# A change to a kernel

A Trainium2 kernel in Tile. Each change is traced through the code before it is run; then its result is given, and at the end why.

## The inputs

From the reference program:

~~~python
D_MODEL = 2048
BATCH = 1
SEQ = 128
DEPTH = 1
DEC_BATCH = 1
DEC_SEQ = 256
PAST_LEN = 128
GRID_W = 64
GLA_HEADS = 4
GLA_DK = 128
GLA_DV = 256
GLA_KEY_WIDTH = GLA_HEADS * GLA_DK
GLA_VAL_WIDTH = GLA_HEADS * GLA_DV
GLA_RANK = 16
GLA_TAU = 16.0
FOURIER_GROUPS = 4
FOURIER_GROUP_DIM = 256
FOURIER_WIDTH = FOURIER_GROUPS * FOURIER_GROUP_DIM
IN_COLS = 2 * GLA_KEY_WIDTH + 2 * GLA_VAL_WIDTH + 2 * GLA_RANK + FOURIER_WIDTH
FFN_HIDDEN = ((8 * D_MODEL + 3 * 256 - 1) // (3 * 256)) * 256
N_MOD = 6
EPS = 1e-6
kernel_name = "hybrid_gla_fnet_diffusion_step"
_drawn_inputs = setup_inputs
def setup_inputs(seed: int = 0) -> dict:
    key = jax.random.key(seed)
    ks = jax.random.split(key, 32)
    f32 = jnp.float32
    nrm = lambda i, shape, s: (jax.random.normal(ks[i], shape, f32) * s)
    gain = lambda i, shape: 1.0 + 0.05 * jax.random.normal(ks[i], shape, f32)
    st_shape = (DEC_BATCH, DEPTH, GLA_HEADS, GLA_DK, GLA_DV)
    return {
        'x_prompt': nrm(0, (BATCH, SEQ, D_MODEL), 1.0),
        'x_sample': nrm(1, (DEC_BATCH, DEC_SEQ, D_MODEL), 1.0),
        'state_gla_fwd': nrm(2, st_shape, 1.0),
        'state_gla_bwd': nrm(3, st_shape, 1.0),
        'c': nrm(4, (DEC_BATCH, D_MODEL), 1.0),
        'c_ctx': nrm(5, (D_MODEL,), 1.0),
        'w_ada': nrm(6, (DEPTH, D_MODEL, N_MOD * D_MODEL), D_MODEL ** -0.5),
        'b_ada': nrm(7, (DEPTH, N_MOD * D_MODEL), 0.02),
        'norm_pre_mix': gain(8, (DEPTH, D_MODEL)),
        'norm_post_mix': gain(9, (DEPTH, D_MODEL)),
        'norm_pre_ffn': gain(10, (DEPTH, D_MODEL)),
        'norm_post_ffn': gain(11, (DEPTH, D_MODEL)),
        'w_in': nrm(12, (DEPTH, D_MODEL, IN_COLS), D_MODEL ** -0.5),
        'w_a2_fwd': nrm(13, (DEPTH, GLA_RANK, GLA_KEY_WIDTH), GLA_RANK ** -0.5),
        'b_a_fwd': nrm(14, (DEPTH, GLA_KEY_WIDTH), 0.1),
        'w_a2_bwd': nrm(15, (DEPTH, GLA_RANK, GLA_KEY_WIDTH), GLA_RANK ** -0.5),
        'b_a_bwd': nrm(16, (DEPTH, GLA_KEY_WIDTH), 0.1),
        'gla_out_norm': gain(17, (DEPTH, GLA_HEADS, GLA_DV)),
        'w_br_gla': nrm(18, (DEPTH, GLA_VAL_WIDTH, D_MODEL), GLA_VAL_WIDTH ** -0.5),
        'w_br_four': nrm(19, (DEPTH, FOURIER_WIDTH, D_MODEL), FOURIER_WIDTH ** -0.5),
        'w_gate': nrm(20, (DEPTH, D_MODEL, 2 * D_MODEL), D_MODEL ** -0.5),
        'b_gate': nrm(21, (DEPTH, 2 * D_MODEL), 0.02),
        'w_out': nrm(22, (DEPTH, D_MODEL, D_MODEL), D_MODEL ** -0.5),
        'w_ffn_gate': nrm(23, (DEPTH, D_MODEL, FFN_HIDDEN), D_MODEL ** -0.5),
        'w_ffn_up': nrm(24, (DEPTH, D_MODEL, FFN_HIDDEN), D_MODEL ** -0.5),
        'w_ffn_down': nrm(25, (DEPTH, FFN_HIDDEN, D_MODEL), FFN_HIDDEN ** -0.5),
    }
def setup_inputs(seed=0):
    import zlib
    import numpy as np
    out = dict(_drawn_inputs(seed))
    spreads = {}
    factors = {'state_gla_fwd': 6.813, 'state_gla_bwd': 6.951, 'gla_out_norm': 3.031, 'b_gate': 8.0}
    for name, (base, spread) in spreads.items():
        noise = np.random.default_rng([zlib.crc32(name.encode()), seed]).standard_normal(out[name].shape)
        drawn = base * np.exp(spread * noise) if base else spread * noise
        out[name] = __import__('jax').numpy.asarray(drawn.astype(out[name].dtype))
    for name, factor in factors.items():
        out[name] = (out[name] * factor).astype(out[name].dtype)
    return out
~~~

## The kernel

This version passes the check below. Parts that the changes do not touch are left out, as marked.

~~~python
import math
from contextlib import ExitStack
import numpy as np
import concourse.bass as bass
import concourse.tile as tile
from concourse import mybir
from concourse._compat import with_exitstack
from concourse.masks import make_identity
F32 = mybir.dt.float32
F32R = mybir.dt.float32r
U32 = mybir.dt.uint32
AF = mybir.ActivationFunctionType
ALU = mybir.AluOpType
PSUM = bass.MemoryType.PSUM
DRAM = bass.MemoryType.DRAM
ENG = mybir.EngineType
P = 128
D = 2048
KT = D // P
TC = 128
TL = 256
T = TC + TL
CH = 64
NH = 4
DK = 128
DV = 256
TAU = 16.0
EPS = 1e-6
FF = 5632
FT = FF // P
FC = 4
# ... lines 32 to 38 stand in the diff
C_SELS = 640
C_SELR = C_SELS + 2
C_COEF = C_SELR + 64
C_SEL3 = C_COEF + 2
HC, HL = TC // 2 + 1, TL // 2 + 1
HT = HC + HL
C_CE = C_SEL3 + 96
C_CS = C_CE + 4 * 129
C_OD = C_CS + 2 * P
C_CT = C_OD + 4 * 129
NC = C_CT + 2 * (HT + HL)
def _constants():
# ... lines 51 to 74 left out
    for g in range(4):
        at = C_CE + 129 * g
        c[:, at : at + P] = np.roll(ce[:, :P], 32 * g, axis=1)
        c[:, at + P] = ce[:, P]
# ... lines 79 to 82 left out
    places = [[(0, n) for n in range(HC)] + [(1, n) for n in range(HL)]]
    places.append([(0, n) for n in range(1, HC - 1)] + [(1, n) for n in range(1, HL - 1)])
    for m, wave in enumerate((np.cos, np.sin)):
        for r_, (seg, n) in enumerate(places[m]):
            N, first = ((TC, 0), (TL, HC))[seg]
# ... lines 88 to 90 left out
            at = C_CT + m * (HT + HL) + (first if r_ < P else HT)
            c[r_ % P, at : at + N // 2 + 1] = v
    return c
@with_exitstack
def tile_step(ctx: ExitStack, tc: tile.TileContext, a, o):
    nc = tc.nc
    PE, ACT, DVE, POOL, SP = nc.tensor, nc.scalar, nc.vector, nc.gpsimd, nc.sync
    ctx.enter_context(nc.allow_non_contiguous_dma(reason="small column loads"))
    const = ctx.enter_context(tc.tile_pool(name="const", bufs=1))
    actp = ctx.enter_context(tc.tile_pool(name="actp", bufs=1))
    wp = ctx.enter_context(tc.tile_pool(name="wp", bufs=4))
    dram = ctx.enter_context(tc.tile_pool(name="dram", bufs=1, space=DRAM))
# ... lines 103 to 105 left out
    POOL.memset(spad, 0.0)
    eps_t = const.tile([P, 1], F32, name="eps_t")
    ones = const.tile([P, P], F32, name="ones")
    POOL.memset(eps_t, EPS)
    POOL.memset(ones, 1.0)
# ... lines 111 to 122 left out
    ctx.enter_context(tc.manual_schedule(engines={ENG.PE, ENG.Activation, ENG.DVE, ENG.Pool}))
    segs = ((0, TC, 0), (TC, T, 1))
    def alloc_A():
        return tuple(actp.tile([P, KT, T], F32R, tag=f"A_{n}", name=f"A_{n}") for n in ("hi", "lo"))
    def alloc_r(t, name):
        return tuple(actp.tile([P, 8, T], F32R, tag=f"{t}_{n}", name=f"{name}_{n}") for n in ("hi", "lo"))
    def halves(t):
        tl = [actp.tile([P, 8, T], F32, tag=f"{t}_{n}", name=f"{t}{n}") for n in ("hi", "lo")]
        return lambda k: tl[k // 8][:, k % 8, :], tl
# ... lines 132 to 157 stand in the diff
        if b == "o":
            srcs += two(a["w_in"], 8 + i)
        elif b == "b":
            folded.add(len(srcs))
            srcs.append(a["w_br_four"][i])
        else:
            srcs.append(a["w_br_gla"][i])
    for i in range(KT):
        srcs += two(a["w_out"], i)
    HEAD = 3
# ... lines 168 to 170 left out
    first = [two(a["w_" + kind], j) for kind, _, j in ffn_order[:HEAD]]
    srcs += [f[g] for g in range(2) for f in first]
    for kind, _, j in ffn_order[HEAD:]:
        srcs += two(a["w_" + kind], j)
    srcs = iter(enumerate(srcs))
    raws, ready = [], []
    spare_raws, depth = [], [0]
    def load(raw=None):
        n, src = next(srcs, (0, None))
        if src is not None:
            spare = spare_raws.pop() if raw is None and spare_raws else None
            if spare:
                raw = spare.tile([P, G], F32, tag="raw3", name="raw3", bufs=3)
            elif raw is None:
# ... lines 185 to 187 left out
            raws.append((raw, 1 if n in folded else 2 if n in across else 0, spare))
    fold_in = []
    def fold(raw):
        ws = fold_in[0].tile([P, 2, 4, P], F32, tag="ws", name="ws")
        w = raw.rearrange("p (g i c) -> p i g c", g=4, i=2)
        DVE.tensor_add(ws[:, 0], w[:, 0], w[:, 1])
        DVE.tensor_sub(ws[:, 1], w[:, 1], w[:, 0])
        return ws.rearrange("p i g c -> p (i g c)")
# ... lines 196 to 198 left out
    wq = const.tile([P, KT, 4], F32, name="wq")
    def fold_across(raw):
        x, y = raw.rearrange("p (g i x) -> i p g x", g=2, i=2)
        DVE.tensor_sub(y, x, y)
        DVE.scalar_tensor_tensor(x, x, 2.0, y, op0=ALU.mult, op1=ALU.subtract)
        n, h = divmod(next(crossed), 2)
        ACT.copy(
            wq[:, 2 * n : 2 * n + 2, 2 * h : 2 * h + 2],
            raw.rearrange("p (g i k c) -> p i c k g", g=2, i=2, k=2)[:, 1, 0],
        )
    def split(at=None, eng=DVE, hold=False, defer=None):
        if raws:
            raw, pairs, spare = raws.pop(0)
            if spare and depth[0] > 2:
                spare_raws.append(spare)
            if pairs == 2:
                fold_across(raw)
            while low_due:
                low_due.pop()()
            hi, lo = (
                p.tile([P, G], F32R, tag=t, name=n, bufs=b)
                for n, (p, t, b) in zip(("whi", "wlo"), at or ((wp, "whi", 4), (wp, "wlo", 4)))
# ... lines 221 to 223 left out
            def rest():
                ACT.copy(hi, raw)
                sub = lambda: eng.tensor_sub(lo, raw, hi.bitcast(F32))
                sub() if defer is None else defer.append(sub)
                ready.append((hi, lo))
            if pairs == 2:
                ACT.copy(hi, raw)
                low_due.append(lambda: (DVE.tensor_sub(lo, raw, hi.bitcast(F32)), ready.append((hi, lo))))
            elif pairs and hold:
                half_done.append(rest)
            else:
                rest()
    def settle():
        if half_done:
            half_done.pop()()
    def push(at=None, eng=DVE, hold=False):
        if not depth[0]:
            load()
        while len(raws) < depth[0]:
            load()
        split(at, eng, hold)
    def take():
        return ready.pop(0)
    def grab(hold=False):
        w = take()
        push(hold=hold)
        return w
    def step(side):
        if side is not None:
            next(side, None)
    def gemm(dst, w, x, kts, n=P, n0=0, k0=0, first=True, last=True):
        for k in range(kts):
            for j, (wi, xi) in enumerate(((0, 0), (0, 1), (1, 0))):
                PE.matmul(
                    dst, w[wi][:, k * n + n0 : k * n + n0 + P], x[xi][:, k0 + k, :],
                    start=first and k == 0 and j == 0, stop=last and k == kts - 1 and j == 2,
                )
    def products(w, todo, by_tile=False):
        order = [(x, y) for x in ((0, 1),) for y in todo] if by_tile else [((0,), y) for y in todo] + [((1,), y) for y in todo]
        for ws, (dst, stat, mov, first, last) in order:
            for w_ in ws:
                for m in range(2):
                    for x_ in range(2 - w_):
                        PE.matmul(
                            dst, stat[x_][m], mov(w[w_], m),
                            start=first and w_ == m == x_ == 0, stop=last and w_ == m == 1,
# ... lines 270 to 272 left out
    def proj(pool, x, dst, side=None):
        p = pool.tile([P, T], F32, tag="mm", name="pmm")
        for g in range(2):
            gemm(p, grab(), x, 8, k0=8 * g, first=g == 0, last=g == 1)
            if g:
                dst(p)
            step(side)
    def paced(gen, rate):
        due = 0.0
        while True:
            due += rate[0]
            while due >= 1.0:
                due -= 1.0
                if next(gen, 1) is not None:
                    return
            yield
    def split_act(hi, lo, src):
        ACT.copy(hi, src)
        DVE.tensor_sub(lo, src, hi.bitcast(F32))
# ... lines 292 to 299 left out
        for _ in range(n):
            PE.matmul(dst, ones, spad.rearrange("p a b -> p (a b)")[:, 0:T], start=True, stop=True)
    def rsqrt(dst, src, scale):
        ACT.activation(dst, src, AF.Sqrt, bias=eps_t[:, 0:1], scale=scale)
        DVE.reciprocal(dst, dst)
    def rows(pool, dst, r, bufs=2):
# ... lines 306 to 308 left out
        PE.matmul(dst, ones, dg, start=True, stop=True)
    hT = alloc_A()
    psm = ctx.enter_context(tc.tile_pool(name="psm", bufs=3, space=PSUM))
    pss = ctx.enter_context(tc.tile_pool(name="pss", bufs=5, space=PSUM))
    with ExitStack() as s:
        pa = s.enter_context(tc.tile_pool(name="pa", bufs=1))
        pb = s.enter_context(tc.tile_pool(name="pb", bufs=2))
# ... lines 316 to 355 left out
        scr = actp.tile([P, 8, T], F32, tag="B_lo", name="scr")
        pv = [psm.tile([P, 512], F32, tag="mm", name="pv") for _ in range(3)]
        pv += [pss.tile([P, 512], F32, tag="side", name="pv") for _ in range(3)]
        pgm = pss.tile([P, 512], F32, tag="side", name="pgm")
        pgv, pmod = pgm[:, 0:256], pgm[:, 256:512]
        px = pss.tile([P, T], F32, tag="side", name="px")
        def gemv(kb, ks=range(KT)):
# ... lines 363 to 371 left out
        def vprod(kb, w, parts, ts=range(3)):
# ... lines 373 to 378 left out
            for j, t, g in order:
                x_, w_ = js[j]
# ... lines 381 to 386 left out
        def flush(acc, first, dst=None, bank=px):
# ... lines 388 to 391 left out
        def xprod(u, kb, w, bank=px):
            def mm():
                for j, (x_, w_) in enumerate(passes(w)):
                    PE.matmul(bank, w_[:, u * P : (u + 1) * P], hT[x_][:, kb, :], start=j == 0, stop=j == 2)
            return mm, lambda dst=None: flush(xacc[u], kb == 0, dst, bank)
        def lrprod(kb):
            def mm():
# ... lines 399 to 402 left out
            return mm, lambda dst=None: flush(lracc, kb == 0, dst)
# ... lines 404 to 430 left out
        for kb in range(KT):
# ... lines 432 to 439 left out
            todo = []
            if kb > 4 and kb % 4 == 2:
                todo.append(lrprod(kb - 6))
            both = kb > 2
            if both:
                xs = [xprod(u, kb - 1, prev[1], bank) for u, bank in enumerate((px, pgm[:, 0:T]))]
            elif kb:
                todo += [xprod(u, kb - 1, prev[1]) for u in range(XU)]
            todo += [None] * (4 - len(todo))
            flushes = [t[1] if t else lambda: None for t in todo]
            def pe_x(n):
                if todo[n]:
                    todo[n][0]()
# ... lines 453 to 457 left out
            DVE.tensor_mul(xr, xn(kb), rstd if kb else px)
# ... lines 459 to 461 left out
            if kb:
                ev = pb.tile([P, 256], F32, tag="ev", name="ev")
                ACT.copy(ev, pgv)
# ... lines 465 to 470 left out
            if kb == 0:
                for _ in range(6):
                    PE.matmul(pv[5][:, 0:P], ones, ones, start=True, stop=True)
            pe_x(1)
            pm = pb.tile([P, 2, 2], F32, tag="pm", name="pm", bufs=2)
            DVE.tensor_reduce(
                pm, pmod.rearrange("p (m q r) -> p m r q", m=2, q=4)[:, :, 0:2, :], axis=mybir.AxisListType.X, op=ALU.add,
            )
            DVE.tensor_scalar(
                mods[:, 1, kb, :], pm[:, 1, :], bsc1[:, 0, kb : kb + 1], norms[:, 0, kb : kb + 1],
                op0=ALU.add, op1=ALU.mult,
            )
            DVE.tensor_scalar_add(mods[:, 0, kb, :], pm[:, 0, :], cols[:, 0, kb : kb + 1])
            for lo, hi, c in segs:
# ... lines 485 to 488 left out
                if kb == 0:
                    ACT.activation(
                        hT[0][:, kb, lo:hi], xr[:, lo:hi], AF.Identity,
# ... lines 492 to 494 left out
            if kb:
                split_act(hT[0][:, kb, :], hT[1][:, kb, :], hf)
            else:
                ACT.copy(rstd, px)
                DVE.tensor_sub(hT[1][:, kb, :], hf, hT[0][:, kb, :].bitcast(F32))
# ... lines 500 to 504 left out
            if both:
                for mm, _ in xs:
                    mm()
                for _, fl in reversed(xs):
# ... lines 509 to 516 left out
        qk = actp.tile([P, 8, T], F32, tag="C_hi", name="qk")
        lrmm, lrflush = lrprod(KT - 4)
        lrmm()
        lrflush(qk[:, 7, :])
        push()
        vr = [actp.tile([P, 3, 1024], F32R, tag=t, name="vr") for t in ("B_hi", "B_lo")]
        for t in range(3):
            vprod(KT - 1, prev[0], range(3), (t,))
            if t < XU:
                mm, fl = xprod(t, KT - 1, prev[1])
                mm()
                fl(qk[:, t, :])
            for g in range(2):
                cs = slice(512 * g, 512 * g + 512)
                split_act(vr[0][:, t, cs], vr[1][:, t, cs], pv[2 * t + g])
            if t:
                push()
    adap = ctx.enter_context(tc.tile_pool(name="adap", bufs=1))
    def ada_tail(pr, m, half):
        ev = adap.tile([P, 256], F32, tag="adev", name="adev")
        ACT.copy(ev, pr)
        yield
        pt = pss.tile([P, 2, P], F32, tag="side", name="ptm")
        for b in range(2):
            PE.transpose(pt[:, b, :], ev[:, b * P : (b + 1) * P], ident)
        src = pt.rearrange("p b (j r) -> p j b r", r=32)
        mh = mods[:, m, 8 * half : 8 * half + 8, :]
        for c in range(2):
            DVE.tensor_copy(mh[:, :, c].rearrange("p (j b) -> p j b", b=2), src[:, :, :, c])
        bc = lambda v: v[:, 8 * half : 8 * half + 8].unsqueeze(2).to_broadcast([P, 8, 2])
        DVE.tensor_add(mh, mh, bc(bsc1[:, 1, :] if m == 4 else cols[:, m, :]))
        w1 = {2: 1, 4: 2, 5: 3}.get(m)
        if w1 is not None:
            DVE.tensor_mul(mh, mh, bc(norms[:, w1, :]))
    def ada_rest(todo):
        for m, half in todo:
            acc = adap.tile([P, 2, 1024], F32, tag="adacc", name="adacc")
            for k in range(KT):
                w = adap.tile([P, 1024], F32, tag="adaw", name="adaw", bufs=2)
                SP.dma_start(w, a["w_ada"][m - 2, half, k])
                for c in range(2):
                    if k == 0:
                        DVE.tensor_scalar_mul(acc[:, c, :], w, spad[:, k, c : c + 1])
                    else:
                        DVE.scalar_tensor_tensor(
                            acc[:, c, :], w, spad[:, k, c : c + 1], acc[:, c, :], op0=ALU.mult, op1=ALU.add,
                        )
                yield
            yield
            pr = pss.tile([P, 256], F32, tag="side", name="pr")
            for c in range(2):
                for j in range(4):
                    PE.matmul(
                        pr[32 * j : 32 * j + 32, :], selr[:, 32 * c : 32 * c + 32],
                        acc[:, c, j * 256 : (j + 1) * 256], start=c == 0, stop=c == 1,
# ... lines 572 to 592 stand in the diff
        DVE.tensor_add(t, *(x[:, k : k + 2, :].bitcast(F32) for x in hT))
        ACT.copy(r[:, :, 0 : HC + 1 : HC], t[:, :, 0 : TC + 1 : TC])
        for lo, n, e in ((0, TC, 0), (TC, TL, HC)):
            h, o = n // 2, HT + (0 if lo == 0 else HC - 2)
# ... lines 597 to 610 stand in the diff
        cg = actp.tile([P, 8 * T], F32R, tag="C_lo", name="cg")
        tri, a2, lr = cg[:, 0:512], cg[0:98, 768:1792], cg[0:98, 7 * T : 8 * T]
        part = pg.tile([P, 512], F32R, name="a2part")
        raw3 = [pg.tile([P, 768], F32, tag=t, name="raw3") for t in ("la", "lah", "lal")]
        SP.dma_start(raw3[0][:, 0:640], a["consts"][:, 0:640])
        SP.dma_start(raw3[0][:, 640:736], a["consts"][:, C_SEL3 : C_SEL3 + 96])
        for c in range(2):
# ... lines 618 to 621 left out
        mask = pg.tile([P, 2, CH], U32, name="mask")
        ss = pg.tile([P, 3, 4], F32, name="ss")
# ... lines 624 to 627 left out
        def gla():
            def split2(tags, src):
                out = [pg.tile([P, src.shape[1], src.shape[2]], F32R, tag=t, name="part") for t in tags]
                split_act(*out, src)
                return out
            def mm3(dst, w, x, first, last):
                for j, (wi, xi) in enumerate(((0, 0), (0, 1), (1, 0))):
                    PE.matmul(dst, w[wi], x[xi], start=first and j == 0, stop=last and j == 2)
            for h in range(NH):
                vh = [[v[:, t, h * DV : (h + 1) * DV] for v in vr] for t in range(3)]
                kr = pss.tile([P, 3, P], F32, tag="side", name="kr")
                for t in range(3):
                    PE.transpose(kr[:, t, :], kT[:, h, t * P : (t + 1) * P], ident)
                krs = pg.tile([P, 3, P], F32, tag="krs", name="krs")
                ACT.copy(krs, kr)
                att = pg.tile([P, 3, P], F32, tag="att", name="att")
                POOL.memset(att, 0.0)
                s0 = []
                for d in range(2):
                    s0.append(pg.tile([P, 1, DV], F32, tag=f"s0{d}", name="s0"))
                    SP.dma_start(s0[d], a["s0"][d, h])
                yield
                qin, kin, kcr, kout, dec = [], [], [], [], []
                z = [pss.tile([P, n, 2, P], F32, tag="side", name="z") for n in (2, 1)]
# ... lines 652 to 656 left out
                yield
                la = pg.tile([P, 3, 2, P], F32, tag="la", name="la")
                lap = [la[:, 0:2], la[:, 2:3]]
                for n in range(2):
                    ACT.activation(lap[n], z[n], AF.Abs)
                ACT.activation(la, la, AF.Exp, scale=-1.0)
                ACT.activation(la, la, AF.Ln, bias=1.0)
                for n in range(2):
                    DVE.scalar_tensor_tensor(lap[n], z[n], 0.0, lap[n], op0=ALU.min, op1=ALU.subtract)
                lah, lal = (pg.tile([P, 3, 2, P], F32R, tag=t, name=t) for t in ("lah", "lal"))
                split_act(lah, lal, la)
                yield
                if h == 0:
                    yield
                    yield
                for d in range(2):
                    bT = pss.tile([P, T], F32, tag="side", name="bT")
                    for t in range(3):
                        for j, l in enumerate((lah, lal)):
# ... lines 676 to 679 left out
                    sx = pss.tile([P, 2, P], F32, tag="side", name="sx")
                    for j, l in enumerate((lah, lal)):
# ... lines 682 to 684 left out
                    eb = pg.tile([P, T], F32, tag=f"eb{d}", name="eb")
                    ACT.activation(eb, bT, AF.Exp)
                    ki = pg.tile([P, T], F32, tag=f"ki{d}", name="ki")
                    ACT.activation(ki, bT, AF.Exp, scale=-1.0)
                    ko = pg.tile([P, 2, P], F32, tag=f"ko{d}", name="ko")
                    ACT.activation(ko, sx, AF.Exp)
                    qi = pg.tile([P, T], F32, tag=f"qi{d}", name="qi")
                    DVE.scalar_tensor_tensor(qi, eb, DK**-0.5, qT[:, h, :], op0=ALU.mult, op1=ALU.mult)
                    DVE.tensor_mul(ki, ki, kT[:, h, :])
                    DVE.tensor_mul(ko, ko, krs[:, 0 : 2 + d : 1 + d, :])
                    last = 0 if d else CH - 1
                    tot = chunks(eb)[:, :, d, last : last + 1]
                    kc = pg.tile([P, 3, CH], F32, tag=f"kc{d}", name="kc")
                    DVE.tensor_mul(kc, chunks(ki)[:, :, d, :], tot.to_broadcast([P, 3, CH]))
                    dc = pg.tile([P, 1], F32, tag=f"dc{d}", name="dc")
                    c = 5 if d else 2
                    e0, e1 = c * CH + last, (c + 1 - 2 * d) * CH + last
                    DVE.tensor_mul(dc, eb[:, e0 : e0 + 1], eb[:, e1 : e1 + 1])
                    qin.append(qi)
                    kin.append(ki)
                    kcr.append(kc)
                    kout.append(ko)
                    dec.append((tot, dc))
                    yield
                ats = []
                for d in range(2):
                    ats.append(pss.tile([P, 3, CH], F32, tag="side", name="at"))
# ... lines 712 to 714 left out
                cr = pss.tile([P, 3, CH], F32, tag="side", name="cr")
# ... lines 716 to 726 left out
                yield
                am = pg.tile([P, 3, CH], F32, tag="am", name="am")
                POOL.memset(am, 0.0)
# ... lines 730 to 733 left out
                yield
                for d in range(2):
                    ACT.copy(att[hf(d), :, (1 - d) * CH : (2 - d) * CH], cr[hf(d)])
# ... lines 737 to 739 left out
                yield
                kp = [split2((f"koh{d}", f"kol{d}"), kout[d]) for d in range(2)]
                apt = pg.tile([P, 2, 3, P], F32R, tag="la", name="ap")
                ap = [apt[:, 0], apt[:, 1]]
                split_act(*ap, att)
                yield
                qpt = [pg.tile([P, 2, 3, P], F32R, tag=t, name="qp") for t in ("lah", "lal")]
                qp = [[q[:, d] for q in qpt] for d in range(2)]
                for d in range(2):
                    split_act(*qp[d], qin[d].rearrange("p (t i) -> p t i", t=3))
                sp = [split2((f"s0h{d}", f"s0l{d}"), s0[d]) for d in range(2)]
                S = {}
                for d in range(2):
                    for n in range(2):
                        t = n * (1 + d)
                        dl = pss.tile([P, DV], F32, tag="side", name="dl")
                        mm3(dl, [k[:, n, :] for k in kp[d]], vh[t], True, True)
                        new = pg.tile([P, 1, DV], F32, tag=f"S{d}{n}", name="S")
                        if n == 0:
                            ACT.copy(new[:, 0, :], dl)
# ... lines 760 to 765 left out
                    yield
                for t in range(3):
                    po = pss.tile([P, DV], F32, tag="side", name="po")
# ... lines 769 to 773 left out
                    ACT.copy(on(t, h), po.rearrange("p (a b) -> p a b", a=2))
                    junk = pg.tile([P, DV], F32, tag="krs", name="junk")
                    ACT.activation(junk, po, AF.Square, accum_out=ss[:, t, h : h + 1])
                    yield
            rs = pg.tile([P, 3, 4], F32, name="rs")
            ACT.activation(rs, ss, AF.Sqrt, bias=eps_t[:, 0:1], scale=1.0 / DV)
            DVE.reciprocal(rs, rs)
            for t in range(3):
                for h in range(NH):
                    z = on(t, h)
                    DVE.tensor_scalar_mul(z, z, rs[:, t, h : h + 1])
# ... lines 785 to 792 stand in the diff
        DVE.tensor_sub(lr[64:96], plr[64:96, :], lr[64:96].bitcast(F32))
        POOL.memset(lr[96:98].bitcast(F32), 1.0)
        DVE.tensor_copy(tri, raw3[0][:, 0:512])
        DVE.tensor_copy(mask, raw3[0][:, C_MASK : C_MASK + 2 * CH].rearrange("p (a b) -> p a b", a=2))
        for c in range(2):
            dst = a2.rearrange("p (h d j) -> p d h j", d=2, j=P)[:, c]
            raw, up = (x.rearrange("p (h j) -> p h j", j=P) for x in (raw3[1 + c][0:98, 0:512], part[0:98]))
# ... lines 800 to 834 stand in the diff
        fold_in.append(pc)
        pw = 448
        d2 = pc.tile([P, 2 * pw], F32R, name="d2")
        cd = pc.tile([P, NC - C_CE], F32, name="cd")
        SP.dma_start(cd, a["consts"][:, C_CE:NC])
        table = lambda at, n, rows=P: cd[0:rows, at - C_CE : at - C_CE + n]
        eT, dT, pnr = [], [], []
        def places():
            cl = actp.tile([P, 6 * pw + HT], F32R, tag="C_lo", name="edT")
            pairs = [x[:, n * pw : n * pw + 2 * HT] for x, k in ((cl, 6), (d2, 2)) for n in range(k)]
            eT.extend(pairs[:4])
            dT.extend(pairs[4:])
# ... lines 847 to 857 stand in the diff
                return lo + P * n, min(hi, lo + P * n + P)
            def turned(h, m):
                y = pc.tile([P, 2, 2, P], F32, tag="hr" if m else "ht", name="yq")
                for n in range(2):
                    lo, hi = rows_of(m, n)
                    r_ = hi - lo
                    pp = pss.tile([P, 2, 129], F32, tag="side", name="pp")
                    for k in range(2):
                        g = 2 * h + k
                        if m == 0:
                            PE.matmul(pp[0:r_, k, :], X[g][:, lo:hi], table(C_CE + 129 * g, 129), start=True, stop=False)
                            PE.matmul(pp[0:r_, k, :], xq[:, lo:hi], table(C_OD + 129 * g, 129), start=False, stop=True)
                        else:
                            off = (P - 32 * g) % P
                            PE.matmul(pp[0:r_, k, 0:P], X[g][:, lo:hi], table(C_CS + off, P), start=True, stop=True)
                    ACT.copy(y[0:r_, n], pp[0:r_, :, 0:P])
# ... lines 874 to 877 left out
            def along(m, pe, stat):
                _, _, at = parts[m]
                r_ = rows_of(m, 1)[1] - rows_of(m, 1)[0]
                PE.matmul(pe, stat(0, P), table(C_CT + at, HT), start=True, stop=False)
                PE.matmul(pe[:, HC:HT], stat(1, r_), table(C_CT + at + HT, HL, r_), start=False, stop=True)
            for h in range(2):
                for m, dst in enumerate((eT, dT)):
                    y = turned(h, m)
                    yield
                    for k in range(2):
                        pe = pss.tile([P, HT], F32, tag="side", name="pe")
                        along(m, pe, lambda n, r_: y[0:r_, n, k, :])
                        split_act(dst[2 * h + k][:, 0:HT], dst[2 * h + k][:, HT:], pe)
                    if h == 1 and m == 0:
                        pn = pss.tile([P, HT], F32, tag="side", name="pn")
                        along(0, pn[0:96], lambda n, r_: nyq[0:r_, n, :])
                        ACT.copy(pnr[0][0:96], pn[0:96])
                        DVE.tensor_sub(pnr[0][64:96], pn[64:96], pnr[0][64:96].bitcast(F32))
# ... lines 896 to 902 stand in the diff
                    SP.dma_start(
                        wr[g : g + 65 : 32, :].rearrange("p (i c) -> p i c", c=P),
                        src.rearrange("i p c -> p i c").to_broadcast([3, 8, P]),
                    )
                    if g % 2:
                        yield
                w = wn[:, n * h : n * h + n]
                ACT.copy(w, wr)
# ... lines 911 to 992 stand in the diff
        def gate_of():
            u = next(gorder, None)
            if u is not None:
                b, i = u
                g = pm.tile([P, T], F32, tag="gate", name="gate", bufs=4)
# ... lines 998 to 1004 stand in the diff
            if raw_gates and (u is None or len(raw_gates) > 1):
                g = raw_gates.pop(0)
                ACT.activation(g, g, AF.Sigmoid)
# ... lines 1008 to 1014 stand in the diff
                    c = slice(512 * m + k * P, 512 * m + (k + 1) * P)
                    PE.matmul(pf[:, 0 : 2 * HT], w[0][:, c], x[k], start=k == 0, stop=False)
                    PE.matmul(pf[:, 0:HT], w[1][:, c], x[k][:, 0:HT], start=False, stop=m == 1 and k == 3)
                if m == 0:
                    PE.matmul(pf[:, 0:HT], wn[0:96, i * P : (i + 1) * P], pnr[0][0:96], start=False, stop=True)
                ACT.copy(d[:, m], pf[:, HT : 2 * HT])
                DVE.tensor_add(d[:, m], d[:, m], pf[:, 0:HT])
            g, _ = gates.pop(("b", i))
            for lo, n, base in ((0, TC, 0), (TC, TL, HC)):
                h = n // 2
                DVE.tensor_add(y[:, lo : lo + h], d[:, 0, base : base + h], d[:, 1, base : base + h])
                DVE.tensor_sub(
                    y[:, lo + h : lo + n], d[:, 0, base + h : base : -1], d[:, 1, base + h : base : -1],
                )
            DVE.tensor_mul(y, y, g)
# ... lines 1030 to 1047 stand in the diff
                    mT = alloc_A()
                p = psm.tile([P, T], F32, tag="mm", name="pmm")
                gemm(p, grab(hold=True), oT, 8)
                g, y = gates.pop((b, i))
                DVE.tensor_mul(g, g, p)
                DVE.tensor_add(y, y, g)
                settle()
# ... lines 1055 to 1065 stand in the diff
        pe = s.enter_context(tc.tile_pool(name="pe", bufs=2))
        hid_of = lambda: tuple(
            pe.tile([P, FC, T], F32R, tag=f"hid_{n}", name=f"hid_{n}", bufs=1) for n in ("hi", "lo")
        )
        ep = [pe.tile([P, 512], F32, name=f"ep{n}", bufs=1) for n in range(6)]
        pd_stack = s.enter_context(ExitStack())
        pd = pd_stack.enter_context(tc.tile_pool(name="pd", bufs=2))
# ... lines 1073 to 1078 left out
        def add_sq(total, src, first):
            sq = total if first else pd.tile([P, T], F32, tag="sq", name="sq")
            ACT.activation(sq, src, AF.Square)
            return None if first else sq
        def wout(p, i):
# ... lines 1084 to 1089 left out
            else:
                DVE.tensor_add(qs[0], qs[0], sq0)
                pr = pd.tile([P, T], F32, tag="pr", name="pr")
                DVE.tensor_mul(pr, mg32(i), x1(i))
                DVE.tensor_add(qs[1], qs[1], pr)
                DVE.tensor_add(qs[2], qs[2], sq2)
        def wout_last(p, i):
            sq0, sq2 = (pd.tile([P, T], F32, tag="sq", name="sq") for _ in range(2))
            pr = pd.tile([P, T], F32, tag="pr", name="pr")
# ... lines 1099 to 1102 left out
            return sq0, pr, sq2
        rate[0] = 0.7
# ... lines 1105 to 1107 left out
        for i in range(KT):
            p = psm.tile([P, T], F32, tag="mm", name="pmm")
            for g in range(2):
# ... lines 1111 to 1113 left out
                else:
                    w = take()
                    if raw2 is None:
# ... lines 1117 to 1128 left out
                gemm(p, w, mT, 8, k0=8 * g, first=g == 0, last=g == 1)
# ... lines 1130 to 1134 left out
                step(ada)
            if i == KT - 4:
                for _ in ada_gen:
                    pass
        E0, S0, S12 = (pss.tile([P, 2, 3, 64], F32, tag="side", name="pst") for _ in range(3))
        def wide_sum(dst, *src):
            for t in range(3):
                for n, x in enumerate(src):
# ... lines 1143 to 1147 left out
        prow, prow2 = (pss.tile([P, T], F32, tag="side", name="prow") for _ in range(2))
# ... lines 1149 to 1153 left out
        hp = [psm.tile([P, T], F32, tag="mm", name="pmm") for _ in range(HEAD - 1)]
        def narrow_warm(n):
            for _ in range(n):
# ... lines 1157 to 1177 left out
        def res_a(k):
            (POOL if k else DVE).tensor_add(x1(k), t1s.pop(k), x1(k))
        hp.insert(0, pss.tile([P, T], F32, tag="side", name="pmm"))
# ... lines 1181 to 1190 left out
        zt = [pss.tile([P, T], F32, tag="side", name="z") for _ in range(2)]
        zx = psm.tile([P, T], F32, tag="mm", name="zx")
# ... lines 1193 to 1266 left out
        def left_sums():
# ... lines 1268 to 1272 left out
            def parts(dst, src):
# ... lines 1274 to 1302 left out
        for _, src in srcs:
# ... lines 1304 to 1377 left out
        def ada_last():
            m = 5
            acc, wt = (adap.tile([P, 2, 512], F32, tag="adaw", name=n, bufs=2) for n in ("acc5", "w5"))
            for q in range(4):
# ... lines 1382 to 1394 left out
                pr = psm.tile([P, P], F32, tag="mm", name="pr")
# ... lines 1396 to 1406 left out
                pt = psm.tile([P, P], F32, tag="mm", name="ptm")
# ... lines 1408 to 1425 left out
            p = psm.tile([P, T], F32, tag="mm", name="pmm")
# ... lines 1427 to 1438 left out
                bank[c, n] = pss.tile([P, 512], F32, tag="side", name="pgu")
# ... lines 1440 to 1470 left out
        def turn_hid(dst, t, pool, tag):
            pt = pool.tile([P, FC, P], F32, tag=tag, name="ptr")
# ... lines 1473 to 1489 left out
        rate[0] = 0.85
        ada = paced(ada_last(), rate)
        pd_tiles, hid_last, x1b, done = None, None, None, 0
        for kind, c, i in steps[:-4]:
# ... lines 1494 to 1501 left out
            if kind == "D":
# ... lines 1503 to 1511 left out
                todo = [
# ... lines 1513 to 1548 left out
        s.enter_context(tc.manual_schedule(engines={ENG.PE, ENG.Activation, ENG.DVE, ENG.Pool, ENG.SP}))
# ... lines 1550 to 1552 left out
        ws = []
# ... lines 1554 to 1584 left out
        py = {}
# ... lines 1586 to 1588 left out
            py[t, q] = pool.tile([P, 4, P], F32, tag="side" if pool is pss else "mm", name="py")
# ... lines 1590 to 1690 left out
    d["w_in"] = _tiles(np.concatenate([wi[:, :1024], wi[:, 2048:3072], fo], 1))
# ... lines 1692 to 1697 left out
    d["w_gate"] = _tiles(x["w_gate"][0])
# ... lines 1699 to 1729 left out
~~~

## The check

Each version is built for the chip and then run in the instruction-level simulator with its race detector on. The run must end, and the outputs must be finite and agree with the reference within bounds. A version can fail by a data race, a semaphore race, a deadlock, NaN or inf, wrong values, a read of memory that it has not written, or a refusal by the build. The simulator fills memory that was never written with NaN and refuses most reads of bytes that still belong to an earlier tile. Tile gives a tile its slot at its first write; tiles of one tag take their slots in the order in which the code first writes them, while other ready work may be reordered; a deadlock over slots is found when the kernel is built.

## Change 1, to the kernel above

~~~diff
--- before.py
+++ after.py
@@ -32,7 +32,8 @@
 NFC = FT // FC
 G = 1024
 XU = 2
-EARLY = 6
+GF = 26
+BF = 10
 GD = 256
 C_TRI = 0
 C_MASK = 512
@@ -132,26 +133,33 @@
     def two(w, i):
         return [w[i, 0], w[i, 1]]
     srcs = [a["w_v"][k] for k in range(KT)]
-    for i in range(XU, 8):
+    qk_order = [i for i in (4, 5, *range(XU, 4), 6, 7)]
+    for i in qk_order:
         srcs += two(a["w_in"], i)
-    for i in range(32):
+    for i in range(GF):
         srcs += two(a["w_gate"], i)
-    in_order = []
-    for i in range(EARLY):
-        in_order += [("f", n) for n in ((i,) if i < 4 else (2 * i - 4, 2 * i - 3))] + [("o", i)]
+    turns = 2 * (32 - GF)
+    after = [[] for _ in range(turns)]
+    for n in range(8):
+        after[n].append(("ends", n))
+        after[n + 1] += [("f", 0, n), ("parts", n + 1)]
+    left = turns - 9
+    for n in range(8):
+        after[9 + n * left // 8].append(("f", 1, n))
     across = set()
-    for b, n in in_order:
-        if b == "o":
-            srcs += two(a["w_in"], 8 + n)
-        for h in range(2 if b == "f" else 0):
+    for at, todo in enumerate(after):
+        srcs.append(a["w_gate"][GF + at // 2, at % 2])
+        for _, h, n in [x for x in todo if x[0] == "f"]:
             src = a["w_in"][16 + 4 * h : 20 + 4 * h, n // 4, :, 256 * (n % 4) : 256 * (n % 4) + 256]
             across.add(len(srcs))
             srcs.append(src.rearrange("n p x -> p n x"))
     fourier = iter(range(KT))
-    mix_order = [("o", i) for i in range(EARLY, 8)] + [("b", next(fourier)) for _ in range(3)]
+    mix_order = [("o", 0), ("o", 1)]
+    for i in range(2, 8):
+        mix_order += [("o", i)] + [("b", next(fourier)) for _ in range(BF * (i - 1) // 6 - BF * (i - 2) // 6)]
     for i in range(KT):
         mix_order.append(("a", i))
-        if i < KT - 3:
+        if i in (1, 2, 4, 6, 8, 10):
             mix_order.append(("b", next(fourier)))
     folded = set()
     for b, i in mix_order:
@@ -572,21 +580,15 @@
                     )
             yield from ada_tail(pr, m, half)
     def ada_gemv(m, half):
-        def fetch(k):
+        pr = pss.tile([P, 256], F32, tag="side", name="pr")
+        for k in range(KT):
             w = adap.tile([P, 1024], F32, tag="adaw", name="adaw", bufs=2)
             SP.dma_start(w, a["w_ada"][m - 2, half, k])
-            return w
-        w = fetch(0)
-        yield
-        pr = pss.tile([P, 256], F32, tag="side", name="pr")
-        for k in range(KT):
-            following = fetch(k + 1) if k < KT - 1 else None
             for j in range(4):
                 PE.matmul(
                     pr[32 * j : 32 * j + 32, :], spad[:, k, :], w[:, j * 256 : (j + 1) * 256],
                     start=k == 0, stop=k == KT - 1,
                 )
-            w = following
             yield
         yield from ada_tail(pr, m, half)
     def over_ends(k, t, r):
@@ -597,14 +599,15 @@
             hi = lo + n - 1
             DVE.tensor_add(r[:, :, e + 1 : e + 1 + h], t[:, :, lo + 1 : lo + 1 + h], t[:, :, hi : hi - h : -1])
             DVE.tensor_sub(r[:, :, o : o + h - 1], t[:, :, lo + 1 : lo + h], t[:, :, hi : hi - h + 1 : -1])
-    def over_parts(k, r, x):
-        split_act(*(y[:, k % 4 : k % 4 + 2, :] for y in x), r)
+    def over_parts(k, r):
+        x = hF[k // 4]
+        split_act(*(x[:, k % 4 : k % 4 + 2, n, :] for n in range(2)), r)
     gates_d = dram.tile([32, P, T], F32, name="gates_d")
     qT, kT = qk[:, 0:4, :], qk[:, 4:8, :]
     def on(t, h):
         return qk[:, h:8:4, t * P : (t + 1) * P]
     rate = [1.0]
-    ada_gen = ada_rest([(m, half) for m in (2, 3, 4) for half in range(2)][:5])
+    ada_gen = ada_rest([(m, half) for m in (2, 3) for half in range(2)])
     ada = paced(ada_gen, rate)
     with ExitStack() as s:
         pg = s.enter_context(tc.tile_pool(name="pg", bufs=1))
@@ -785,8 +788,7 @@
                 yield
         def keep(t, i):
             return lambda p: ACT.copy(t[:, i, :], p)
-        for i in range(XU, 4):
-            proj(psm, hT, keep(qT, i), ada)
+        proj(psm, hT, keep(kT, 0), ada)
         plr = pss.tile([P, T], F32, tag="side", name="plr")
         PE.matmul(plr[0:96, :], raw3[0][:, 640:736], qk[:, 7, :], start=True, stop=True)
         ACT.copy(lr[0:96], plr[0:96, :])
@@ -800,35 +802,97 @@
             ACT.copy(up, raw)
             DVE.tensor_scalar_mul(dst, up.bitcast(F32), coef[0:98, 1:2])
             DVE.scalar_tensor_tensor(dst, raw, coef[0:98, 0:1], dst.bitcast(F32), op0=ALU.mult, op1=ALU.add)
-        for i in range(4):
-            proj(psm, hT, keep(kT, i), ada)
         gl = gla()
-        hF = []
-        def ahead():
-            both = actp.tile([P, 2, 4, T], F32R, tag="C_lo", name="hF")
-            hF.extend(both[:, n] for n in range(2))
-            for k in range(0, 4, 2):
-                t, r = (pg.tile([P, 2, T], F32, tag=n, name=n) for n in ("la", "lah"))
-                over_ends(k, t, r)
-                over_parts(k, r, hF)
-                yield
-        pre = ahead()
+        summed = ada_gemv(4, 0)
         def side():
             while True:
-                if next(gl, 1) is None or next(pre, 1) is not None:
-                    next(ada, None)
-                yield
+                for n in range(4):
+                    next(gl, None)
+                    next(summed if n == 3 else ada, None)
+                    yield
         sd = side()
-        rate[0] = 1.0
-        for i in range(32):
-            def gate(p, i=i):
-                g = pg.tile([P, T], F32, tag="gz", name="gz", bufs=2)
+        for i in qk_order[1:]:
+            proj(psm, hT, keep(qk, i), sd)
+        def gate(pool, i):
+            def dst(p):
+                g = pool.tile([P, T], F32, tag="gz", name="gz", bufs=2)
                 ACT.activation(g, p, AF.Identity, bias=bgate[:, i : i + 1])
                 SP.dma_start(gates_d[i], g)
-            proj(psm, hT, gate, sd)
-        for g in (gl, pre):
+            return dst
+        for i in range(GF):
+            proj(psm, hT, gate(pg, i), sd)
+        for g in (gl, summed):
             for _ in g:
                 pass
+    X = []
+    parts = ((0, HT, 0), (HT, T, HT + HL))
+    fs = ctx.enter_context(ExitStack())
+    px = fs.enter_context(tc.tile_pool(name="px", bufs=1))
+    with ExitStack() as s:
+        more = s.enter_context(tc.tile_pool(name="more", bufs=1))
+        hF = [actp.tile([P, 4, 2, T], F32R, tag=t, name="hF") for t in ("C_lo", "B_hi", "B_lo")]
+        hF.append(more.tile([P, 4, 2, T], F32R, tag="hF", name="hF"))
+        spare_raws.extend([more] * 3)
+        depth[0] = 5
+        sums, folds = [], {}
+        def ends(n):
+            t, r = (more.tile([P, 2, T], F32, tag=z, name=z) for z in ("t", "r"))
+            over_ends(2 * n, t, r)
+            folds[n] = r
+        def across_n(h, n):
+            if n == 0:
+                sums[:] = [pss.tile([P, 2, hi - lo], F32, tag="side", name="pfo") for _ in range(2) for lo, hi, _ in parts]
+            w = take()
+            push()
+            w_of = [x.rearrange("p (g i k c) -> p i k g c", g=2, i=2, k=2) for x in w]
+            for k in range(2):
+                kt = 2 * n + k
+                x = hF[kt // 4][:, kt % 4]
+                for g in range(2):
+                    for i, (lo, hi, _) in enumerate(parts):
+                        p = sums[2 * g + i]
+                        PE.matmul(p, w_of[0][:, i, k, g, :], x[:, :, lo:hi], start=kt == 0, stop=False)
+                        PE.matmul(p[:, 0], w_of[1][:, i, k, g, :], x[:, 0, lo:hi], start=False, stop=kt == KT - 1)
+            if n == 7:
+                for g in range(2):
+                    X.append(px.tile([P, T], F32, tag="yb", name="X", bufs=4))
+                    for i, (lo, hi, _) in enumerate(parts):
+                        p = sums[2 * g + i]
+                        ACT.copy(X[-1][:, lo:hi], p[:, 1])
+                        DVE.tensor_add(X[-1][:, lo:hi], X[-1][:, lo:hi], p[:, 0])
+        def run_after():
+            for at, todo in enumerate(after):
+                for what, *n in todo:
+                    if what == "ends":
+                        ends(*n)
+                    elif what == "parts":
+                        if n[0] in folds:
+                            over_parts(2 * n[0], folds.pop(n[0]))
+                    else:
+                        if n[0] == 0 and n[1] in folds:
+                            over_parts(2 * n[1], folds.pop(n[1]))
+                        if n == [1, 5]:
+                            depth[0] = 2
+                            spare_raws.clear()
+                        across_n(*n)
+                yield
+        ra = run_after()
+        for i in range(GF, 32):
+            proj(psm, hT, gate(more, i), ra)
+        depth[0] = 0
+        xq = px.tile([P, HT], F32, name="xq")
+        POOL.memset(xq, 0.0)
+        qb = pss.tile([P, HT], F32, tag="side", name="pfq")
+        for kb in range(0, KT, 4):
+            for x_ in range(2):
+                for k in range(kb, kb + 4):
+                    q = 32 * (k % 4)
+                    PE.matmul(
+                        qb[q : q + 4, :], wq[:, k, :], hF[k // 4][:, k % 4, x_, 0:HT].bitcast(F32),
+                        start=kb == 0 and x_ == 0, stop=kb == KT - 4 and x_ == 1,
+                    )
+        for q in range(0, P, 32):
+            ACT.copy(xq[q : q + 4, :], qb[q : q + 4, :])
     four_d = dram.tile([KT, P, T], F32, name="four_d")
     with ExitStack() as s:
         pc = s.enter_context(tc.tile_pool(name="pc", bufs=1))
@@ -847,11 +911,7 @@
             pnr.append(cl[:, 6 * pw :])
         nyq = pc.tile([P, 2, 96], F32, name="nyq")
         POOL.memset(nyq, 0.0)
-        xq = pc.tile([P, HT], F32, name="xq")
-        POOL.memset(xq, 0.0)
         wn = pc.tile([P, D], F32R, name="wn")
-        X = []
-        parts = ((0, HT, 0), (HT, T, HT + HL))
         def dft():
             def rows_of(m, n):
                 lo, hi, _ = parts[m]
@@ -896,7 +956,7 @@
         def nyq_weights():
             n = D // 2
             for h in range(2):
-                wr = pc.tile([P, n], F32, tag="ws", name="wr")
+                wr = pc.tile([P, n], F32, name="wr")
                 POOL.memset(wr, 0.0)
                 for g in range(4):
                     src = a["w_br_four"][8 * h : 8 * h + 8, 32 * g : 32 * g + 1, (2 * g + 1) * P : (2 * g + 2) * P]
@@ -911,82 +971,26 @@
                 DVE.tensor_sub(w[32:64], wr[32:64], w[32:64].bitcast(F32))
                 yield
         df = dft()
+        summed = ada_gemv(4, 1)
+        rate[0] = 0.4
         def side():
             while True:
+                next(summed, None)
                 next(df, None)
                 next(ada, None)
                 yield
         sd = side()
         nw = nyq_weights()
-        rate[0] = 0.0
-        xb = [pss.tile([P, T], F32, tag="side", name="pfo") for _ in range(4)]
-        qb = pss.tile([P, HT], F32, tag="side", name="pfq")
         oT = alloc_r("B", "o")
-        due = []
-        def across_n(n):
-            for h in range(2):
-                w = take()
-                push()
-                four_w = [x.rearrange("p (g i k c) -> p i k g c", g=2, i=2, k=2) for x in w]
-                for w_ in range(2):
-                    for k in range(2):
-                        kt = 2 * n + k
-                        first, last = kt == 0 and w_ == 0, kt == KT - 1 and w_ == 1
-                        for x_ in range(2 - w_):
-                            mov = hF[x_][:, kt % 4, :]
-                            for g in range(2):
-                                for i, (lo, hi, _) in enumerate(parts):
-                                    PE.matmul(
-                                        xb[2 * h + g][:, lo:hi], four_w[w_][:, i, k, g, :], mov[:, lo:hi],
-                                        start=first and x_ == i == 0, stop=last and i == 1,
-                                    )
-                if h == 0:
-                    for k, r in due:
-                        over_parts(k, r, hF)
-                    due.clear()
-            for x_ in range(2):
-                for k in range(2 * n, 2 * n + 2):
-                    q = 32 * (k % 4)
-                    PE.matmul(
-                        qb[q : q + 4, :], wq[:, k, :], hF[x_][:, k % 4, 0:HT].bitcast(F32),
-                        start=k < 4 and x_ == 0, stop=k >= KT - 4 and x_ == 1,
-                    )
-            if 2 * n + 4 < KT:
-                t, r = (pc.tile([P, 2, T], F32, tag=z, name=z) for z in ("ht", "hr"))
-                over_ends(2 * n + 4, t, r)
-                due.append((2 * n + 4, r))
         def gcol(p, i):
-            pool, tag = (psm, "mm") if i < EARLY else (pss, "side")
-            pt = pool.tile([P, T], F32, tag=tag, name="pt")
+            pt = pss.tile([P, T], F32, tag="side", name="pt")
             for t in range(3):
                 PE.transpose(pt[:, t * P : (t + 1) * P], on(t, i // 2)[:, i % 2, :], ident)
             g = pc.tile([P, T], F32, tag="gs", name="gs")
             ACT.activation(g, p, AF.Silu)
             DVE.scalar_tensor_tensor(g, g, gnorm[:, i : i + 1], pt, op0=ALU.mult, op1=ALU.mult)
             split_act(oT[0][:, i, :], oT[1][:, i, :], g)
-        with ExitStack() as wide:
-            more = wide.enter_context(tc.tile_pool(name="more", bufs=1))
-            spare_raws.extend([more] * 3)
-            depth[0] = 5
-            for at, (b, n) in enumerate(in_order):
-                if b == "o":
-                    proj(psm, hT, lambda p: gcol(p, n))
-                else:
-                    across_n(n)
-                    if n % 2:
-                        next(nw, None)
-                if at == len(in_order) - 4:
-                    depth[0] = 2
-                    spare_raws.clear()
-            depth[0] = 0
         pm = s.enter_context(tc.tile_pool(name="pm", bufs=1))
-        for g in range(4):
-            X.append(pm.tile([P, T], F32, tag="yb", name="X", bufs=4))
-            ACT.copy(X[g], xb[g])
-        for q in range(0, P, 32):
-            ACT.copy(xq[q : q + 4, :], qb[q : q + 4, :])
-        for _ in nw:
-            pass
         places()
         gates, raw_gates = {}, []
         gorder = iter([u for u in mix_order if u[0] != "o"])
@@ -998,7 +1002,7 @@
                 SP.dma_start(g, gates_d[i + (16 if b == "b" else 0)])
                 y = None
                 if b == "a":
-                    y = pm.tile([P, T], F32, tag="yb", name="yb", bufs=4)
+                    y = px.tile([P, T], F32, tag="yb", name="yb", bufs=4)
                     SP.dma_start(y, four_d[i])
                 gates[u] = g, y
                 raw_gates.append(g)
@@ -1008,7 +1012,7 @@
         def four(i):
             w = grab(hold=True)
             d = pm.tile([P, 2, HT], F32, tag="fd", name="fd")
-            y = pm.tile([P, T], F32, tag="yb", name="y", bufs=4)
+            y = px.tile([P, T], F32, tag="yb", name="y", bufs=4)
             for m, x in enumerate((eT, dT)):
                 pf = (pss if m else psm).tile([P, 512], F32, tag="side" if m else "mm", name="pf")
                 for k in range(4):
@@ -1030,18 +1034,19 @@
             SP.dma_start(four_d[i], y)
             settle()
         mT, late = None, []
-        beside = ada_gemv(4, 1)
         for b, i in mix_order:
             if b == "o":
-                if i == EARLY + 1:
+                if i == 1:
                     gate_of()
                 proj(psm, hT, lambda p: gcol(p, i), sd)
-                if i == EARLY + 1:
+                next(nw, None)
+                if i == 1:
                     gate_of()
                 continue
             if b == "b":
-                for _ in df:
-                    pass
+                for g in (df, nw):
+                    for _ in g:
+                        pass
                 four(i)
             else:
                 if mT is None:
@@ -1055,11 +1060,9 @@
                 if late:
                     split_act(*late.pop())
                 late.append((mT[0][:, i, :], mT[1][:, i, :], y))
-                next(beside, None)
             gate_of()
-        for _ in beside:
-            pass
         split_act(*late.pop())
+    fs.close()
     mg32, _ = halves("B")
     x1, x1t = halves("C")
     with ExitStack() as s:
~~~

### Trace

1. Hunks in order.
- Constants: `EARLY` goes; `GF = 26`, `BF = 10`.
- `srcs`: `qk_order`, 26 gate tiles, `after` interleaving gate halves with Fourier weights, new `mix_order`.
- `ada_gemv`: `pr` (pss, "side") made first; "adaw" fetched per k.
- `over_parts`: writes `hF[k // 4]`, shape [P,4,2,T].
- `ada_gen`: four items, (4,0) moves to `summed`.
- First `proj` is kT 0, before `plr`.
- `side()` drives `gl`, `summed`, `ada`; new pools `px`, `more`; `hF` on C_lo, B_hi, B_lo, "hF"; `sums` and `qb` in pss; `X`, `xq` in `px`.
- `xq`, `X`, `parts` leave `pc`; `wr` gets its own tag.
- Second `summed` (4,1); old `across_n` removed; `gcol` always pss.
- "yb" moves to `px`; `mix_order` loop; `fs.close()`.

2. Weight stream. `qk_order` = 4,5,2,3,6,7. The first `proj` takes tile 4 into `kT[0]`, then `keep(qk, i)` for 5,2,3,6,7, matching `srcs`. `turns` = 12, `left` = 3; `9 + n*3//8` gives 9,9,9,10,10,10,11,11. Each turn has one gate half in `srcs`, then its "f" entries; `proj` grabs one half, then `step(ra)` runs one turn. Six projs give 12 turns. The orders agree. Fourier tiles in `mix_order`: differences of `10*(i-1)//6` are 1,2,2,1,2,2 = 10, plus six after "a" tiles = 16.

3. Does `plr` read `qk[:, 7, :]` before it is overwritten? `PE.matmul(plr...)` is written before the `qk_order[1:]` loop, and slot 7 is written last. Tile's write-after-read edge on `qk` closes it.

4. Does `gla` read q or k before they are written? `sd` steps after each half; the copy `dst(p)` precedes the second step. Steps 1-2 are proj 5, 3-4 proj 2, 5-6 proj 3, 7-8 proj 6, 9-10 proj 7. Head 0 needs `kT[0]` (written before step 1) and `qT[0]` (written by `fl(qk[:, t, :])`). Printed yields per head: 3 to `lah`, 2 extra for h = 0, 2 for d, 3, 1, 4, 3: 18 for head 0, 16 otherwise. `on(0, 0)` = `qk[:, 0:8:4, ...]` is written near step 16 and touches slots 0 and 4 only, after head 0 has used them. Head 1 starts at step 19, past step 10. Total 66 plus the tail; the loop has 62 steps and `for g in (gl, summed)` drains the rest.

5. PSUM slots in the gla phase: does "side" (5 slots) run out? `summed` first runs at step 4; its `pr` is written at k = 0 and stays live for 16 advances, steps 4 to 64, until `ACT.copy(ev, pr)`. Four slots remain. The gla peak is `ats[0]`, `ats[1]`, `cr` = 3; `z` and `bT`/`sx` are 2 each. `ada_rest`'s `pr` is written within one advance and copied in that advance's `ada_tail` start, `ptm` likewise in the next. The peak is at most 1+3+1 = 5. Both generators share "adaw" (2 slots); each `w` is consumed in the advance that loads it. "adev" has one slot: `ada` advances are 2 + 46 = 48 by step 62, and each item takes 16+1+1 = 18 yields, so tails fall at advances 18-19 and 36-37, about steps 21-23 and 45-47. `summed`'s tail runs in the drain with `ada` idle, so no `ev` overlaps.

6. `run_after`, first turns. `after[0]` = ends 0. `after[1]` = f(0,0), parts 1, ends 1 (appended at n = 1, after the n = 0 additions). f(0,0): 0 is in `folds`, so `over_parts(0)` writes `hF[0][:, 0:2]`, then reads kt 0,1. parts 1 finds nothing; ends 1 then takes "r" (one slot), whose reader `over_parts(0)` is already written. Turn 8: f(0,7) pops fold 7 and writes `hF[3][:, 2:4]`. "parts" never fires; every slice is written under `hF` just before its first read. h = 1 rereads all four tiles. `hF` sits on C_lo, B_hi, B_lo, whose earlier tiles `cg` and `vr` have their last printed readers in `gla`, drained before. 4·2·384·4 = 12288 bytes equals 8·384·4.

7. `sums` banks. Shapes [P,2,194] = 1552 bytes and [P,2,190] = 1520 bytes, each padded to its own bank. One `start` per bank, at `kt == 0`, on the matmul covering both halves; output 388 or 380 columns, under 512. The Trainium skill, "PSUM — Partial Sum Buffer", says a matmul without the first flag adds where the bit is set, so `p[:, 0]` accumulates lo·hi onto hi·hi. `p[:, 1]` holds hi·lo; `ACT.copy` plus `DVE.tensor_add` sum three passes, with one PSUM input to DVE. The half `p[:, 1]` never sees `stop`; the same page says that flag has no hardware effect, and how the builder treats it is not printed. Four slots are held; the h = 0 tiles are released by the n = 7 copies, written before h = 1 allocates. X order is 2h+g.

8. `wq` and `crossed`. `n, h = divmod(next(crossed), 2)` chooses where `fold_across` stores columns: rows `2n:2n+2`, columns `2h:2h+2`. The old stream sent n outer, h inner, so a plain counter fitted. The new stream sends (0,0)…(0,7), then (1,0)…(1,7). With a counter, the second weight (h=0, n=1) lands at n=0, h=1; the ninth (h=1, n=0) at n=4, h=0; only the first and last match. All 16 places are still written, so no NaN. `crossed` is defined in lines 196-198, left out, and the diff has no hunk there. Since the old code passes and the definition is unchanged, it yields the old order unless it is built from the stream itself. The printed `across` is a set of indices without h or n, which offers nothing to build it from. `qb` then multiplies `wq[:, k, :]` from the wrong k tile with `hF[k // 4]`, and `xq` feeds `turned` through `table(C_OD ...)`.

9. `qb`. Four quadrants, `start` at `kb == 0 and x_ == 0` once per quadrant, each clearing only its own quadrant. `xq` is zeroed, then rows q:q+4 are copied.

10. Mix phase. `df` advances: nyq and `eT`/`dT` come after `places()`. `dft` has about 4 printed yields; o0 and o1 give 4 steps, and "b" drains it. `cl` takes C_lo after `hF[0]`'s last reader in `qb`. "yb": four X tiles hold all 4 slots until `turned` ends; the first `y` is in `four`, after the drain. pss: `summed`'s `pr` lives 16 steps, until o7; `pp`, `pe`, `pf`, `pt` are short-lived. `summed` gets 16 steps: k = 0..15 exactly, and its tail needs two more advances.

11. Is `summed` (4,1) ever finished? `sd` is stepped only in `proj` for "o": 8 projs × 2 = 16 steps. Advance j ends at the yield after k = j−1, so advance 16 ends after k = 15. `ada_tail` starts at advance 17. The drain `for _ in beside` is removed, and the printed drains are `(df, nw)` and later `ada_gen`. So `mods[:, 4, 8:16, :]` is never written, and `pr` has no reader. The FFN modulation reads `mods[:, 4]` in lines left out; a drain there would need the name `summed`, which the old code lacked, and no hunk adds it.

12. Weighing. The `wq` permutation of step 8 gives finite wrong values but rests on an unseen definition and shows only at the final comparison. The missing tail follows from printed counts on every schedule: the upper half of `mods[:, 4]` is unwritten when the FFN scale is read, unless an unseen initialisation fills it. The forecast is a read of unwritten memory, with NaN as the next form.

Verdict before the run: it reads memory that it has not written, or goes out of bounds (chance of passing: 8 in 100).

### Result

The version read memory that it had not written, or went out of bounds.

~~~text
RuntimeError: Attempt to read data for sbuf tensor mods_83 (id: 15) accessed memory that's uninitialized
~~~

## Trying a fix

Step 11 found this: the message's mods_83 is the tile `mods`, likely its `mods[:, 4, 8:16, :]`. A repair must drain the second `summed`, after the mix loop as `beside` was. The order slip of step 8 is mended too: `crossed` must be split h outer.

~~~diff
--- before.py
+++ after.py
@@ -210,5 +210,5 @@
         DVE.tensor_sub(y, x, y)
         DVE.scalar_tensor_tensor(x, x, 2.0, y, op0=ALU.mult, op1=ALU.subtract)
-        n, h = divmod(next(crossed), 2)
+        h, n = divmod(next(crossed), 8)
         ACT.copy(
             wq[:, 2 * n : 2 * n + 2, 2 * h : 2 * h + 2],
@@ -1063,4 +1063,6 @@
             gate_of()
         split_act(*late.pop())
+        for _ in summed:
+            pass
     fs.close()
     mg32, _ = halves("B")
~~~

The drain runs the tail, so `mods[:, 4, 8:16, :]` is written. The tail needs the one "adev" slot. `ada` has made 2 + 47 + 6 = 55 advances by then; its third `ev` is copied in advance 54 and transposed in 55, so the slot is free and no deadlock follows. With `divmod` by 8, columns follow the new stream if `crossed` counts from 0 to 15. That unseen definition is the main risk. Chance of passing: 77 in 100.

The patched version passed the check.

The run confirms that the unwritten part of `mods` was the fault: the drain cures it and keeps the change. It gives up nothing here: before the change `beside` got 16 of its 19 advances in the mix loop, and its tail too ran in the drain after the loop. The patched version was not run on a chip. The `divmod` hunk guessed at the left-out `crossed`; it is not proven needed.

## Why change 1 failed

The rule comes from the code: a generator emits instructions only when advanced, so writes past its last advance do not exist. `ada_gemv` needs 18 advances: 16 for the k loop, the 17th for `ACT.copy(ev, pr)`, the 18th for the writes to `mods`. Before the change, `for _ in beside: pass` guaranteed them. A chip would be harmed too: the reader would take leftover SBUF bytes (not run).

The trace in hindsight. Step 11 decided it: 16 advances, 18 needed.

Step 4, "3, 1, 4, 3: 18 for head 0, 16 otherwise": the `yield` counted as 4 sits in the `d` loop, not the `n` loop, giving 2. The printed counts are 16 and 14, total 58, and head 1 starts at step 17. By the same count `on(0, 0)` is written at step 14, not "near step 16". The tail of `gla` adds three yields, 61 in all, so by the printed yields `gl` ends at step 62 and the drain finds nothing left of it.

Step 5, "2 + 46 = 48": `summed` takes 15 of 62 steps, so it is 2 + 47 = 49. "steps 4 to 64": advance 15 is step 60, and advance 16 falls in the drain.

Step 10, "o0 and o1 give 4 steps, and "b" drains it": o2 also comes before the first "b", so six steps come first, and `df`, with four printed yields, ends at the fifth.

Step 8 guessed at the left-out `crossed`. The patched version passes with the other split, but that does not show that the old split would fail. Steps 11 and 12 rested on an unseen reader; the message settles that nothing initialised the bytes read.

To carry over. When a change moves a generator to a new driver or removes its drain loop, count the advances it now receives against its yields plus one, including any `yield from` tail, and find which writes lie past the last advance.
